# A change to a kernel

A Trainium2 kernel in raw Bass. Each change is traced through the code before it is run; then its result is given, and at the end why.

## The inputs

From the reference program:

~~~python
D_MODEL = 1024
BATCH = 1
SEQ = 256
DEPTH = 1
MLSTM_HEADS = 4
MLSTM_WIDTH = D_MODEL
MLSTM_HEAD_DIM = MLSTM_WIDTH // MLSTM_HEADS
MLSTM_CHUNK = 64
CONV_WIDTH = 4
ATTN_PATTERNS = ((128, 1), (512, 4), (2048, 16))
ATTN_GROUP_HEADS = 4
ATTN_HEAD_DIM = 128
ATTN_HEADS = ATTN_GROUP_HEADS * len(ATTN_PATTERNS)
ATTN_WIDTH = ATTN_HEADS * ATTN_HEAD_DIM
ATTN_OUT_WIDTH = ATTN_GROUP_HEADS * ATTN_HEAD_DIM
ATTN_BLOCK = 128
ALIBI_MAX_BIAS = 8.0
N_EXPERTS = 16
N_EXPERT_GROUPS = 4
EXPERTS_PER_GROUP = N_EXPERTS // N_EXPERT_GROUPS
TOP_K = 2
D_FF_EXPERT = 512
IN_SPLITS = (MLSTM_WIDTH, MLSTM_WIDTH, MLSTM_WIDTH, MLSTM_WIDTH, 2 * MLSTM_HEADS,
             ATTN_WIDTH, ATTN_WIDTH, ATTN_WIDTH, D_MODEL, D_MODEL)
IN_COLS = sum(IN_SPLITS)
EPS = 1e-6
kernel_name = "hybrid_mlstm_dilated_alibi_moe_block"
_drawn_inputs = setup_inputs
def setup_inputs(seed: int = 0) -> dict:
    key = jax.random.key(seed)
    ks = jax.random.split(key, 24)
    nrm = lambda k, shape, s: jax.random.normal(k, shape, jnp.float32) * s
    D, H = D_MODEL, MLSTM_HEADS
    i_b = nrm(ks[5], (DEPTH, H), 0.1)
    f_b = jnp.linspace(3.0, 6.0, H, dtype=jnp.float32)[None, :] + nrm(ks[6], (DEPTH, H), 0.1)
    return {
        "x": nrm(ks[0], (BATCH, SEQ, D), 1.0),
        "c": nrm(ks[1], (BATCH, D), 1.0),
        "ada_w": nrm(ks[2], (DEPTH, D, 6 * D), 0.5 * D ** -0.5),
        "ada_b": nrm(ks[3], (DEPTH, 6 * D), 0.02),
        "w_in": nrm(ks[4], (DEPTH, D, IN_COLS), D ** -0.5),
        "mlstm_conv": nrm(ks[7], (DEPTH, CONV_WIDTH, 2 * MLSTM_WIDTH), CONV_WIDTH ** -0.5),
        "mlstm_gate_b": jnp.concatenate([i_b, f_b], axis=-1),
        "mlstm_norm_g": 1.0 + nrm(ks[8], (DEPTH, MLSTM_WIDTH), 0.02),
        "w_branch_m": nrm(ks[9], (DEPTH, MLSTM_WIDTH, D), MLSTM_WIDTH ** -0.5),
        "w_branch_a": nrm(ks[10], (DEPTH, ATTN_OUT_WIDTH, D), ATTN_OUT_WIDTH ** -0.5),
        "w_out": nrm(ks[11], (DEPTH, D, D), D ** -0.5),
        "router_w": nrm(ks[12], (D, N_EXPERTS), D ** -0.5),
        "router_b": nrm(ks[13], (N_EXPERTS,), 0.01),
        "w_gate_e": nrm(ks[14], (DEPTH, N_EXPERTS, D, D_FF_EXPERT), D ** -0.5),
        "w_up_e": nrm(ks[15], (DEPTH, N_EXPERTS, D, D_FF_EXPERT), D ** -0.5),
        "w_down_e": nrm(ks[16], (DEPTH, N_EXPERTS, D_FF_EXPERT, D), D_FF_EXPERT ** -0.5),
        "norm_mix_g": 1.0 + nrm(ks[17], (DEPTH, D), 0.02),
        "norm_ffn_g": 1.0 + nrm(ks[18], (DEPTH, D), 0.02),
        "final_norm_g": 1.0 + nrm(ks[19], (D,), 0.02),
    }
def setup_inputs(seed=0):
    import zlib
    import numpy as np
    out = dict(_drawn_inputs(seed))
    spreads = {}
    factors = {'mlstm_norm_g': 8.0, 'norm_mix_g': 5.663, 'norm_ffn_g': 2.811, 'final_norm_g': 2.838}
    for name, (base, spread) in spreads.items():
        noise = np.random.default_rng([zlib.crc32(name.encode()), seed]).standard_normal(out[name].shape)
        drawn = base * np.exp(spread * noise) if base else spread * noise
        out[name] = __import__('jax').numpy.asarray(drawn.astype(out[name].dtype))
    for name, factor in factors.items():
        out[name] = (out[name] * factor).astype(out[name].dtype)
    return out
~~~

## The kernel

This version passes the check below. Parts that the changes do not touch are left out, as marked.

~~~python
import math
from contextlib import ExitStack
import concourse.bass as bass
from concourse import mybir
ALU = mybir.AluOpType
ACT = mybir.ActivationFunctionType
F32 = mybir.dt.float32
F32R = mybir.dt.float32r
I32 = mybir.dt.int32
AX_X = mybir.AxisListType.X
P = 128
D = 1024
KT = D // P
T = 256
TT = T // P
NB = 512
KB = 4
EPS = 1e-6
NEG = -1e30
MH, MD = 4, 256
AH, AD, AG = 12, 128, 3
AM = AH // AG
PATTERNS = ((128, 1), (512, 4), (2048, 16))
NE, FF = 16, 512
GROUPS, PER = 4, 4
SLOTS = 64
VISITS = T // SLOTS
RAW, RING = 4, 3
IF_AT = 4 * D
IF_N = 2 * MH
IN_GROUPS = (
# ... lines 32 to 40 left out
GROUP_LIST = IN_GROUPS + [("bm", 0, True), ("bm", NB, True), ("ba", 0, True), ("ba", NB, True),
                          ("wo", 0, False), ("wo", NB, False)]
EARLY = 3
BLOCKS = [(_g, _h * KB, _h == 0, _h == 1) for _h in range(2) for _g in range(EARLY)]
# ... lines 45 to 48 left out
LAST_BLOCK = {g: b for b, (g, _, _, end) in enumerate(BLOCKS) if end}
NBLK = len(BLOCKS)
BLK_IN = 2 * len(IN_GROUPS)
AHEAD = RING - 1
CONV_AT = {3: (0, 0), 4: (0, 1), 5: (1, 0), 6: (1, 1), 7: (2, 0), 8: (3, 0), 9: (3, 1), 10: (2, 1)}
# ... lines 54 to 80 left out
RSLOTS = 19
CHUNKS = 2 * PAIRS * 6
def near(start, kk, k):
    return slice(start + kk // k * k * P + kk % k, start + (kk // k + 1) * k * P, k)
def nearby(row):
    return row.rearrange("q (h p k) -> q h k p", p=P, k=KB)
def dealt(row):
    return row.rearrange("q (h k p) -> q h k p", p=P, k=KB)
PARTS = [(matrix, half) for matrix in ("gate", "up", "down") for half in range(2)]
NPART = len(PARTS)
def build(nc, A, out):
    with ExitStack() as ctx:
        base = (nc.sbuf_base + 63) // 64 * 64
        ctx.enter_context(nc.sbuf_tensor("arena", [P, (nc.sbuf_usable_end - base) // 4 - 32], F32))
        K = 1024
# ... lines 96 to 106 left out
        def sem(name):
            return ctx.enter_context(nc.semaphore(name))
        raw = [at(f"raw{i}", 8 * i, [P, KB, NB]) for i in range(RAW)]
        hi = [at(f"hi{i}", 32 + 8 * i, [P, KB, NB], F32R) for i in range(RING)]
        lo = [at(f"lo{i}", 56 + 8 * i, [P, KB, NB], F32R) for i in range(RING)]
# ... lines 112 to 135 left out
        x_res = at("x_res", 164, [P, TT, D])
        mod = at("mod", 172, [P, 4, D])
# ... lines 138 to 143 left out
        scratch = at("scratch", 136, [P, TT, NB])
        x_res_t = [at("x_res_t0", 188, [P, KB, T]), at("x_res_t1", 156, [P, KB, T])]
        rt = at("rt", 160, [P, 16, TT, NE])
        squares = at("squares", 162, [P, NB])
        xg_hi = at("xg_hi", 120, [P, TT, D], F32R)
        xg_lo = at("xg_lo", 128, [P, TT, D], F32R)
        xe_t = at("xe_t", 156, [P, KT, 4 * SLOTS])
        onehot = at("onehot", 136, [P, TT, 4 * SLOTS], F32R)
# ... lines 152 to 165 left out
        ident = small("ident", [P, P])
        ones = small("ones", [P, P])
# ... lines 168 to 175 left out
        slot_tab = at("slot_tab", tables_at, [P, TT, VISITS * NE + 2])
        comb_tab = at("comb_tab", tables_at + 544 / K, [P, TT, VISITS * NE + 2])
        slot_off = at("slot_off", tables_at + 1088 / K, [P, VISITS, NE])
        rw_scaled = at("rw_scaled", tables_at + 1344 / K, [P, KT, NE])
        shift_part = at("shift_part", tables_at + 1344 / K + 512 / K, [P, KT, NE])
        slot_id = bias_a[:, 0:SLOTS]
        tri_lt = bias_a[:, 128:256]
# ... lines 183 to 190 left out
        st = small("st", [P, 40])
# ... lines 192 to 202 left out
        logit_shift = small("logit_shift", [P, NE])
# ... lines 204 to 206 left out
        many = small("many", [P, 2])
        many_i = small("many_i", [P, 2], I32)
        ps = [ctx.enter_context(nc.psum_tensor(f"ps{i}", [P, 512], F32)) for i in range(8)]
# ... lines 210 to 215 left out
        hi_ready, lo_ready, block_done = sem("hi_ready"), sem("lo_ready"), sem("block_done")
        evac_act, evac_dve = sem("evac_act"), sem("evac_dve")
        consts_ready, acc_zero, ones_column = sem("consts_ready"), sem("acc_zero"), sem("ones_column")
        pick_zero, pick_ready = sem("pick_zero"), sem("pick_ready")
        pool_step, act_step, dve_step = sem("pool_step"), sem("act_step"), sem("dve_step")
        pe_side, act_side, dve_side = sem("pe_side"), sem("act_side"), sem("dve_side")
        qk_ready = sem("qk_ready")
        x_again, fin_loaded = sem("x_again"), sem("fin_loaded")
        ring_loaded = [sem(f"ring_loaded{i}") for i in range(RSLOTS)]
# ... lines 225 to 230 stand in the diff
            "sg_ready", "he_ready", "he_turned", "he_t_ready", "y_out", "y_hi_ready", "y_split"))
        moe_done, squared, last_var, last_sqrt, last_rms, out_early, out_act, out_dve, stored = (sem(n) for n in (
            "moe_done", "squared", "last_var", "last_sqrt", "last_rms", "out_early", "out_act", "out_dve", "stored"))
        order = {"pe": [], "act": [], "dve": []}
        def plan():
# ... lines 236 to 242 left out
            for s in range(NBLK):
# ... lines 244 to 300 left out
                if s == LAST_BLOCK[25]:
# ... lines 302 to 310 stand in the diff
        made = {"pe": 0, "act": 0, "dve": 0}
        def after(eng, *events):
            for e in events:
                engine, count = where[e]
                eng.wait_ge(side_sem[engine], count)
        def event(ins, name):
            engine, count = where[name]
            made[engine] += 1
            assert made[engine] == count, (name, made[engine], count)
            ins.then_inc(side_sem[engine], 1)
        def stepper(eng, s):
            count = [0]
            def step(ins):
                count[0] += 1
                ins.then_inc(s, 1)
                eng.wait_ge(s, count[0])
# ... lines 327 to 333 left out
        def evacuated(eng, g):
            e = evac_engine(g)
            groups = [x for x in range(len(GROUP_LIST)) if evac_engine(x) == e]
            if e == "dve":
                groups = conv_order + groups[len(conv_order):]
            eng.wait_ge(evac_dve if e == "dve" else evac_act, groups.index(g) + 1)
# ... lines 340 to 354 left out
        def block_source(item):
# ... lines 356 to 359 left out
            g, k0, _, _ = BLOCKS[n]
            name, c, _ = GROUP_LIST[g]
            w = {"bm": "w_branch_m", "ba": "w_branch_a", "wo": "w_out"}.get(name, "w_in")
# ... lines 363 to 368 stand in the diff
        def _(sp):
            sp.dma_start(cs[:], A["c"].rearrange("b (p k) -> (b p) k", k=KT)).then_inc(c_loaded, 16)
            sp.dma_start(x_in[:], A["x"][0].rearrange("(t p) n -> p t n", p=P)).then_inc(x_loaded, 16)
            matrices = {"gate": A["w_gate_e"][0], "up": A["w_up_e"][0], "down": A["w_down_e"][0]}
            def load(slot, p, part, e):
                matrix, half = PARTS[part]
# ... lines 375 to 413 left out
            for n in range(4, RSLOTS):
# ... lines 415 to 424 left out
                if n in (11, 12):
                    used_up(sp, ("w", NBLK - 13 + n))
# ... lines 427 to 433 stand in the diff
                load_chunk(n)
# ... lines 435 to 462 left out
        def _(pool):
# ... lines 464 to 486 left out
            pool.dma_start(gate_b[:], A["mlstm_gate_b"][0:1, :].broadcast_to([P, IF_N])).then_inc(small_loaded, 16)
# ... lines 488 to 494 stand in the diff
        @block.scalar
        def _(act):
            A_ = nc.scalar.activation
            step = stepper(act, act_step)
            def split_hi(b):
                src = raw_here(act, ("w", b))
                if b >= RING:
                    act.wait_ge(block_done, b - RING + 1)
                nc.scalar.copy(hi[b % RING][:], src[:]).then_inc(hi_ready, 1)
# ... lines 504 to 549 left out
# ... lines 550 to 557 stand in the diff
                    act.wait_ge(small_loaded, 64)
                    event(nc.scalar.copy(wif[:, :, 0:IF_N], w_if[:]), "wif_hi")
                if s in CONV_AT:
                    gq, half = CONV_AT[s]
                    act.wait_ge(block_done, LAST_BLOCK[gq] + 1)
# ... lines 563 to 663 left out
                if s in (LAST_BLOCK[23], LAST_BLOCK[24]):
                    j = s - LAST_BLOCK[23]
                    half = slice(KB * j, KB * (j + 1))
                    after(act, f"y_f32_{j}", "ffn_col")
# ... lines 668 to 675 stand in the diff
                    for t in range(TT):
# ... lines 677 to 703 stand in the diff
            def turn_out(n):
                act.wait_ge(he_turned, n + 1)
                nc.scalar.copy(he_t[:], ps[6][:].rearrange("p (k s) -> p k s", k=FF // P)).then_inc(he_t_ready, 1)
# ... lines 707 to 723 left out
            def last_norm():
# ... lines 725 to 734 left out
# ... lines 735 to 743 stand in the diff
                gate_silu(p)
                turn_out(p)
                if p % 2 and p < PAIRS - 1:
                    for kb in (0, 2):
                        act.wait_ge(gathered, 4 * (p // 2 + 1) + kb + 1)
# ... lines 749 to 770 left out
# ... lines 771 to 784 stand in the diff
# ... lines 785 to 804 left out
                V.scalar_tensor_tensor(out=dst, in0=src[:].rearrange("p k n -> p (k n)"), scalar=cs[:, k:k + 1], in1=dst,
                                       op0=ALU.mult, op1=ALU.add).then_inc(ada_done, 1)
            def inv_rms(ss, var, name):
                event(V.tensor_scalar(var, ss, 1.0 / D, EPS, ALU.mult, ALU.add), name)
            after(dve, "x_ss")
            inv_rms(st[:, 0:2], st[:, 2:4], "x_var")
# ... lines 811 to 816 stand in the diff
                    cols = slice(n * T, (n + 1) * T)
# ... lines 818 to 848 left out
# ... lines 849 to 855 stand in the diff
# ... lines 856 to 886 left out
                if end and kind == "ba":
                    j = col // NB
                    for n, bank in enumerate(banks):
                        view = sig_ga[:, 4 * j + 2 * n:4 * j + 2 * n + 2, :]
                        ins = V.tensor_tensor(view, ps[bank][:].rearrange("p (c t) -> p c t", c=2), view, ALU.mult)
                    ins.then_inc(evac_dve, 1)
# ... lines 893 to 901 stand in the diff
# ... lines 902 to 906 left out
                        for t in range(TT):
                            view = x_res[:, t, col:col + NB]
                            ins = V.tensor_tensor(view, view, scratch[:, t, :], ALU.add)
# ... lines 910 to 933 stand in the diff
                    dve.wait_ge(consts_ready, 4)
# ... lines 935 to 1039 left out
                if s == FFN_COL_AT[1]:
# ... lines 1041 to 1048 left out
                    event(V.tensor_reduce(logit_shift[:], shift_part[:].rearrange("p k n -> p n k"), AX_X, ALU.add), "shift_sum")
# ... lines 1050 to 1100 stand in the diff
            for t in range(TT):
# ... lines 1102 to 1116 stand in the diff
                        onehot[:, t, :].rearrange("p (e s) -> p e s", e=4),
# ... lines 1118 to 1128 stand in the diff
                    ins.then_inc(y_out, 1)
            def split_y(h):
                cols = slice(h * NB, (h + 1) * NB)
                V.tensor_tensor(y_lo_e[:, cols], y_e[:, cols], y_hi_e[:, cols].bitcast(F32), ALU.subtract).then_inc(y_split, 1)
# ... lines 1133 to 1141 left out
            def split_weights(parts, src, count):
# ... lines 1143 to 1162 stand in the diff
                    gate_y()
# ... lines 1164 to 1223 left out
        def _(pe):
# ... lines 1225 to 1260 left out
            def logits(t, h):
                for k in range(KB):
                    ins = mm(ps[4][:, t * NE:(t + 1) * NE], x_res_t[h][:, k, t * P:(t + 1) * P], rw_scaled[:, KB * h + k, :],
                             start=(t == 0 and h == 0 and k == 0), stop=(h == 1 and k == KB - 1), skip_group_check=True)
                return ins
            for s, (g, k0, first, end) in enumerate(BLOCKS):
# ... lines 1267 to 1289 left out
                elif channel_major:
                    for c in range(4):
# ... lines 1292 to 1301 left out
                        for k in range(KB):
                            if s == EARLY - 1 and c == 3 and k == 2:
                                mod_columns(1, 7)
                            for n, (w, x) in enumerate(((w_hi, x_hi), (w_hi, x_lo), (w_lo, x_hi))):
                                ins = mm(dst, w[:, k, cols], x[:, k0 + k, :],
                                         start=(first and c % 2 == 0 and k == 0 and n == 0),
                                         stop=(end and k == KB - 1 and n == 2), skip_group_check=True)
# ... lines 1309 to 1323 stand in the diff
                            logits(0, 0)
# ... lines 1325 to 1445 left out
                if s == LAST_BLOCK[25] + 1:
                    after(pe, "x1_0", "mod0")
                    for t in range(TT):
                        for k in range(KB):
# ... lines 1450 to 1484 stand in the diff
                    for part in parts:
                        x = (xg_hi, xg_lo)[part]
                        for t in range(TT):
                            ins = mm(dst, x[:, t, kk * P:(kk + 1) * P], onehot[:, t, 0:cols],
                                     start=(part == 0 and kk % 2 == 0 and t == 0), stop=(part == 1 and t == TT - 1),
# ... lines 1490 to 1497 stand in the diff
                        ins = mm(ps[bank][64 * s:64 * s + 64, :], xe_t[:, kk, col + s * SLOTS:col + (s + 1) * SLOTS], w[:, k, :],
                                 start=(kk == 0), stop=(kk == KT - 1))
                        if k == KB - 1:
                            ins.then_inc(chunk_used, 1)
# ... lines 1502 to 1536 left out
            def group_slots(g):
                slots = [(2 * g + e) % RSLOTS for e in range(2)]
# ... lines 1539 to 1560 stand in the diff
                pe.wait_ge(y_out, 2 * p)
# ... lines 1562 to 1568 left out
                if p:
# ... lines 1570 to 1579 stand in the diff
# ... lines 1580 to 1582 left out
                    pe.wait_ge(xe_act, 2 * q + 1)
# ... lines 1584 to 1657 left out
~~~

## The check

Each version is built for the chip and then run in the instruction-level simulator with its race detector on. The run must end, and the outputs must be finite and agree with the reference within bounds. A version can fail by a data race, a semaphore race, a deadlock, NaN or inf, wrong values, a read of memory that it has not written, or a refusal by the build. The simulator fills memory that was never written with NaN and refuses most reads of bytes that still belong to an earlier tile.

## Change 1, to the kernel above

~~~diff
--- before.py
+++ after.py
@@ -225,6 +225,7 @@
         last_loaded = [sem(f"last_loaded{e}") for e in range(2)]
         chunk_used = sem("chunk_used")
         xg_split, weights_high, weights_split = sem("xg_split"), sem("weights_high"), sem("weights_split")
+        xe_early = sem("xe_early")
         onehot_ready, slots_turned, gathered, xe_act, xe_dve, scat_ready, scattered = (sem(n) for n in (
             "onehot_ready", "slots_turned", "gathered", "xe_act", "xe_dve", "scat_ready", "scattered"))
         sg_ready, he_ready, he_turned, he_t_ready, y_out, y_hi_ready, y_split = (sem(n) for n in (
@@ -302,9 +303,11 @@
                     dve += ["x1_0"]; act.append("x1_ss0")
                 if s == LAST_BLOCK[25] + 1:
                     pe.append("x1_turn0"); act.append("x1_turned0")
-            pe += ["wo_t0", "x1_turn1_t0", "x1_turn1_t1", "logits", "bcast3", "rank_sums"]
-            act += ["x1_ss1_t0", "x1_turned1_t0", "x1_ss1_t1", "x1_turned1_t1", "x1_sqrt", "scores", "xg_hi0", "xg_hi1", "mod3"]
-            dve += ["x1_1_t0", "x1_1_t1", "x1_var", "x1_rms", "logits_all", "picked", "ranks", "many"]
+            pe += ["wo_t0", "wo_t1_0", "x1_turn1_t0", "logits0", "x1_turn1_t1", "logits1", "bcast3", "rank_sums"]
+            act += ["x1_ss1_t0", "x1_turned1_t0", "x1_sqrt0", "x1_ss1_t1_0", "x1_ss1_t1_1", "x1_turned1_t1", "x1_sqrt1", "scores",
+                    "xg_hi0_0", "xg_hi1_0", "mod3", "xg_hi0_1", "xg_hi1_1"]
+            dve += ["x1_1_t0", "x1_var0", "x1_rms0", "x1_1_t1_0", "x1_1_t1_1", "logits_all0", "x1_copied1_t1", "x1_var1", "x1_rms1",
+                    "logits_all1", "picked", "rank0", "ranks", "comb", "many"]
         plan()
         side_sem = {"pe": pe_side, "act": act_side, "dve": dve_side}
         where = {n: (e, i + 1) for e, names in order.items() for i, n in enumerate(names)}
@@ -363,6 +366,8 @@
             return A[w][0].rearrange("(k p) n -> p k n", p=P)[:, k0:k0 + KB, c:c + NB]
         def hm_bank(h, k):
             return ps[(0, 1, 4, 5)[2 * h + k // 2]][:, (k % 2) * T:(k % 2 + 1) * T]
+        def last_bank(h):
+            return (ps[3], ps[6])[h][:, 0:T]
         m_i, m_f, m_abs, m_lf, m_cum, m_ng, m_g, m_floor, m_den, m_ss, m_rec, m_tmp = range(12)
         block = ctx.enter_context(nc.Block())
         @block.sync
@@ -427,7 +432,7 @@
                 if n in (13, 15, 17):
                     sp.wait_ge(block_done, NBLK - 2 + (n - 13) // 2)
                 load_chunk(n)
-            after(sp, "logits")
+            after(sp, "logits1")
             sp.dma_start(fin_g[:], A["final_norm_g"].rearrange("(a n) -> a n", a=1).broadcast_to([P, D])).then_inc(fin_loaded, 16)
             for n in range(RSLOTS, CHUNKS - 4):
                 sp.wait_ge(chunk_used, n - RSLOTS + 1)
@@ -488,7 +493,7 @@
             pool.dma_start(rw[:].rearrange("p (h k) n -> p h (k n)", h=2), A["router_w"].rearrange("(h p k) n -> p h (k n)", h=2, p=P)).then_inc(small_loaded, 16)
             pool.dma_start(rb[:], A["router_b"].rearrange("(a n) -> a n", a=1).broadcast_to([P, NE])).then_inc(small_loaded, 16)
             after(pool, "a_prob3")
-            nc.gpsimd.iota(slot_id, pattern=[[1, SLOTS]], base=0, channel_multiplier=0,
+            nc.gpsimd.iota(slot_id, pattern=[[1, SLOTS]], base=1, channel_multiplier=0,
                            allow_small_or_imprecise_dtypes=True).then_inc(consts_ready, 1)
             nc.gpsimd.affine_select(out=tri_lt, in_=ones[:], compare_op=ALU.is_ge, fill=0.0, base=-1,
                                     pattern=[[1, P]], channel_multiplier=-1).then_inc(consts_ready, 1)
@@ -550,8 +555,10 @@
             split_first(0)
             split_hi(1)
             for s in range(NBLK):
-                if s + AHEAD < NBLK and s + AHEAD != EARLY:
+                if s + AHEAD < NBLK and s + AHEAD != EARLY and s != LAST_BLOCK[24]:
                     split_hi(s + AHEAD)
+                if s == LAST_BLOCK[23]:
+                    split_hi(LAST_BLOCK[24] + AHEAD)
                 if s == 1:
                     split_first(1)
                 if s == WIF_AT:
@@ -668,8 +675,8 @@
                     event(nc.scalar.copy(y_hi[:, half, :], sig_gm[:, half, :]), f"y_hi{j}")
                 if s == LAST_BLOCK[25]:
                     after(act, "x1_0")
-                    step(A_(squares[:], x_res[:, 0, 0:NB], ACT.Square, accum_out=st[:, 8:9]))
-                    event(A_(squares[:], x_res[:, 1, 0:NB], ACT.Square, accum_out=st[:, 9:10]), "x1_ss0")
+                    step(A_(squares[:], x_res[:, 0, 0:NB], ACT.Square, scale=1.0 / 32.0, accum_out=st[:, 8:9]))
+                    event(A_(squares[:], x_res[:, 1, 0:NB], ACT.Square, scale=1.0 / 32.0, accum_out=st[:, 9:10]), "x1_ss0")
                     A_(st[:, 30:31], st[:, 2:3], ACT.Sqrt)
                 if s == LAST_BLOCK[25] + 1:
                     after(act, "x1_turn0")
@@ -677,27 +684,40 @@
                         ins = nc.scalar.copy(x_res_t[0][:, :, t * P:(t + 1) * P],
                                              ps[4 + t][:].rearrange("p (c t) -> p c t", c=KB))
                     event(ins, "x1_turned0")
-            for t in range(TT):
-                after(act, f"x1_1_t{t}", *(("x1_ss0",) if t == 0 else ("x1_ss1_t0",)))
-                event(A_(squares[:], x_res[:, t, NB:D], ACT.Square, accum_out=st[:, 10 + t:11 + t]), f"x1_ss1_t{t}")
-                after(act, f"x1_turn1_t{t}")
-                event(nc.scalar.copy(x_res_t[1][:, :, t * P:(t + 1) * P], ps[6 + t][:].rearrange("p (c t) -> p c t", c=KB)),
-                      f"x1_turned1_t{t}")
-            after(act, "x1_var")
-            event(A_(st[:, 24:26], st[:, 24:26], ACT.Sqrt), "x1_sqrt")
-            after(act, "logits_all")
+            def x1_square(t, cols, at_st, name, *befores):
+                after(act, *befores)
+                event(A_(squares[:, 0:cols.stop - cols.start], x_res[:, t, cols], ACT.Square, scale=1.0 / 32.0,
+                         accum_out=st[:, at_st:at_st + 1]), name)
+            def x1_root(t):
+                after(act, f"x1_var{t}")
+                event(A_(st[:, 24 + t:25 + t], st[:, 24 + t:25 + t], ACT.Sqrt), f"x1_sqrt{t}")
+            x1_square(0, slice(NB, D), 10, "x1_ss1_t0", "x1_1_t0", "x1_ss0")
+            after(act, "x1_turn1_t0")
+            event(nc.scalar.copy(x_res_t[1][:, :, 0:P], ps[1][:].rearrange("p (c t) -> p c t", c=KB)), "x1_turned1_t0")
+            x1_root(0)
+            x1_square(1, slice(NB, NB + T), 11, "x1_ss1_t1_0", "x1_1_t1_0", "x1_ss1_t0")
+            x1_square(1, slice(NB + T, D), 13, "x1_ss1_t1_1", "x1_1_t1_1", "x1_ss1_t1_0")
+            after(act, "x1_turn1_t1")
+            event(nc.scalar.copy(x_res_t[1][:, 2:4, P:T], ps[7][:, 0:T].rearrange("p (c t) -> p c t", c=2)), "x1_turned1_t1")
+            x1_root(1)
+            after(act, "logits_all0", "logits_all1")
             event(A_(rt[:, 0], rt[:, 1], ACT.Sigmoid), "scores")
-            for t in range(TT):
-                event(A_(dealt(xg_hi[:, t, :]), nearby(x_res[:, t, :]), ACT.Copy, scale=st[:, 14 + t:15 + t]), f"xg_hi{t}")
+            def gather_rows(t, h):
+                cols = slice(h * NB, (h + 1) * NB)
+                event(A_(dealt(xg_hi[:, t, cols]), nearby(x_res[:, t, cols]), ACT.Copy, scale=st[:, 14 + t:15 + t]), f"xg_hi{t}_{h}")
+            gather_rows(0, 0)
+            gather_rows(1, 0)
             after(act, "bcast3")
             for n in range(2):
                 ins = nc.scalar.copy(mod[:, 3, n * NB:(n + 1) * NB], ps[6 + n][:])
             event(ins, "mod3")
-            def fill_xe(kb, cols, bank):
+            gather_rows(0, 1)
+            gather_rows(1, 1)
+            def fill_xe(kb, cols, bank, done=xe_act):
                 for kk in (2 * kb, 2 * kb + 1):
                     ins = A_(xe_t[:, kk, 0:cols], ps[bank][:, (kk % 2) * T:(kk % 2) * T + cols], ACT.Identity,
                              scale=ffn_col[:, 1, kk:kk + 1], bias=ffn_col[:, 0, kk:kk + 1])
-                ins.then_inc(xe_act, 1)
+                ins.then_inc(done, 1)
             def gate_silu(n):
                 act.wait_ge(chunk_used, 2 * (n * NPART + 2))
                 A_(sg[:], ps[4][:], ACT.Silu).then_inc(sg_ready, 1)
@@ -735,9 +755,11 @@
                 last_store(0)
                 last_scale(1)
                 last_store(1)
-            for kb in (0, 2):
+            for kb in range(3):
                 act.wait_ge(gathered, kb + 1)
-                fill_xe(kb, 4 * SLOTS, 4 + kb)
+                if kb == 2:
+                    after(act, "comb")
+                fill_xe(kb, 4 * SLOTS, 4 + kb, xe_early if kb == 1 else xe_act)
             for p in range(PAIRS):
                 if p:
                     round_y(p - 1)
@@ -771,14 +793,14 @@
         def _(dve):
             V = nc.vector
             step = stepper(dve, dve_step)
-            ramp = rt[:, 15, 0, :]
-            def split_lo(b):
+            def split_lo(b, tiles=slice(0, KB)):
                 dve.wait_ge(hi_ready, whole(b) + 1)
                 if b == 2:
                     dve.wait_ge(acc_done, 1)
                 src = raw[POS[("w", b)] % RAW]
-                V.tensor_tensor(lo[b % RING][:], src[:], hi[b % RING][:].bitcast(F32), ALU.subtract
-                                ).then_inc(lo_ready, 1)
+                ins = V.tensor_tensor(lo[b % RING][:, tiles, :], src[:, tiles, :], hi[b % RING][:, tiles, :].bitcast(F32), ALU.subtract)
+                if tiles.stop == KB:
+                    ins.then_inc(lo_ready, 1)
             def ada(a):
                 if a < ADA_FIRST:
                     dve.wait_ge(ada_landed[a], 32)
@@ -811,6 +833,9 @@
             after(dve, "x_sqrt")
             event(V.reciprocal(st[:, 6:8], st[:, 4:6]), "x_rms")
             after(dve, "c_silu")
+            def mean_square(t, first, last):
+                event(V.scalar_tensor_tensor(out=st[:, 24 + t:25 + t], in0=first, scalar=EPS, in1=last, op0=ALU.add, op1=ALU.add),
+                      f"x1_var{t}")
             def rows_out(j, bank):
                 dve.wait_ge(rows_summed, (4, 6)[j])
                 for n in range(2):
@@ -849,7 +874,7 @@
             split_lo(1)
             ada(4)
             for s in range(NBLK):
-                if s + AHEAD < NBLK and s != 1:
+                if s + AHEAD < NBLK and s not in (1, LAST_BLOCK[24]):
                     split_lo(s + AHEAD)
                 if s == 0:
                     ada(5)
@@ -893,9 +918,13 @@
                     evacuated(dve, g)
                     half = slice(KB * j, KB * (j + 1))
                     event(V.tensor_tensor(sig_gm[:, half, :], sig_gm[:, half, :], sig_ga[:, half, :], ALU.add), f"y_f32_{j}")
+                    if j == 0:
+                        split_lo(LAST_BLOCK[24] + AHEAD, slice(0, 2))
                     after(dve, f"y_hi{j}")
                     event(V.tensor_tensor(y_lo[:, half, :], sig_gm[:, half, :], y_hi[:, half, :].bitcast(F32), ALU.subtract),
                           f"y_lo{j}")
+                    if j == 0:
+                        split_lo(LAST_BLOCK[24] + AHEAD, slice(2, 4))
                 if end and kind == "wo":
                     j = col // NB
                     if j == 0:
@@ -910,24 +939,34 @@
                         event(ins, "x1_0")
                         V.memset(slot_tab[:, :, VISITS * NE:VISITS * NE + 2], -1.0)
                         V.memset(comb_tab[:, :, VISITS * NE:VISITS * NE + 2], 0.0)
-                        for j in range(NE):
-                            V.memset(ramp[:, j:j + 1], float(NE - j))
+                        V.memset(rt[:, 2], 0.0)
+                        V.memset(rt[:, 11:15], 0.0)
+                        V.memset(st[:, 12:13], 0.0)
                         for v in range(VISITS):
-                            V.memset(slot_off[:, v, :], -1.0 - v * SLOTS)
+                            V.memset(slot_off[:, v, :], -1.0 * v * SLOTS)
                     else:
-                        for t in range(TT):
-                            if t == 0:
-                                after(dve, "wo_t0")
+                        after(dve, "wo_t0")
+                        step(V.tensor_tensor(scratch[:, 0, :], ps[banks[0]][:], mod[:, 0, col:col + NB], ALU.mult))
+                        event(V.tensor_tensor(x_res[:, 0, col:col + NB], x_res[:, 0, col:col + NB], scratch[:, 0, :], ALU.add), "x1_1_t0")
+                        after(dve, "x1_ss0", "x1_ss1_t0")
+                        mean_square(0, st[:, 8:9], st[:, 10:11])
+                        after(dve, "x1_sqrt0")
+                        event(V.reciprocal(st[:, 14:15], st[:, 24:25]), "x1_rms0")
+                        for n in range(2):
+                            if n == 0:
+                                after(dve, "wo_t1_0")
                             else:
                                 dve.wait_ge(block_done, s + 1)
-                            ins = V.tensor_tensor(scratch[:, t, :], ps[banks[t]][:], mod[:, 0, col:col + NB], ALU.mult)
-                            if t == 0:
+                            cols = slice(n * T, (n + 1) * T)
+                            ins = V.tensor_tensor(scratch[:, 1, cols], last_bank(n), mod[:, 0, col + n * T:col + (n + 1) * T],
+                                                  ALU.mult)
+                            if n == 0:
                                 step(ins)
                             else:
                                 ins.then_inc(evac_dve, 1)
                                 evacuated(dve, g)
-                            view = x_res[:, t, col:col + NB]
-                            event(V.tensor_tensor(view, view, scratch[:, t, :], ALU.add), f"x1_1_t{t}")
+                            view = x_res[:, 1, col + n * T:col + (n + 1) * T]
+                            event(V.tensor_tensor(view, view, scratch[:, 1, cols], ALU.add), f"x1_1_t1_{n}")
                 if s in ADA_AT:
                     ada(ADA_AT[s])
                 if s == MASKS_AT:
@@ -1050,51 +1089,71 @@
                 if s == SHIFT_LOGIT_AT:
                     after(dve, "shift_logit")
                     event(V.tensor_copy(logit_shift[:], ps[7][:, 0:NE]), "logit_shift")
-            after(dve, "x1_ss0", "x1_ss1_t0", "x1_ss1_t1")
-            step(V.tensor_tensor(st[:, 24:26], st[:, 8:10], st[:, 10:12], ALU.add))
-            inv_rms(st[:, 24:26], st[:, 24:26], "x1_var")
-            after(dve, "x1_sqrt")
-            event(V.reciprocal(st[:, 14:16], st[:, 24:26]), "x1_rms")
-            SC, SEL, IN, T1, T2, OH1, OH2, KEY, W, PICK, R = range(11)
-            after(dve, "logits", "x1_rms", "logit_shift")
-            for t in range(TT):
-                ins = V.scalar_tensor_tensor(out=rt[:, SEL, t, :], in0=ps[4][:, t * NE:(t + 1) * NE], scalar=st[:, 14 + t:15 + t],
-                                             in1=logit_shift[:], op0=ALU.mult, op1=ALU.add)
-            event(ins, "logits_all")
+            SC, SEL, GR, T1, TOP, WINS, W, R, PICK = 0, 1, 2, 3, 4, 5, 8, 10, 9
+            def scale_logits(t):
+                after(dve, f"logits{t}", f"x1_rms{t}", "logit_shift")
+                event(V.scalar_tensor_tensor(out=rt[:, SEL, t, :], in0=ps[4][:, t * NE:(t + 1) * NE], scalar=st[:, 14 + t:15 + t],
+                                             in1=logit_shift[:], op0=ALU.mult, op1=ALU.add), f"logits_all{t}")
+            scale_logits(0)
+            after(dve, "x1_ss1_t1_0")
+            step(V.tensor_tensor(st[:, 11:12], st[:, 9:10], st[:, 11:12], ALU.add))
+            after(dve, "x1_turn1_t1")
+            event(V.tensor_copy(x_res_t[1][:, 0:2, P:T], ps[5][:, 0:T].rearrange("p (c t) -> p c t", c=2)), "x1_copied1_t1")
+            after(dve, "x1_ss1_t1_1")
+            mean_square(1, st[:, 11:12], st[:, 13:14])
+            after(dve, "x1_sqrt1")
+            event(V.reciprocal(st[:, 15:16], st[:, 25:26]), "x1_rms1")
+            scale_logits(1)
             after(dve, "scores")
             step(V.tensor_tensor(rt[:, SEL], rt[:, SC], rb[:].unsqueeze(1).broadcast_to([P, TT, NE]), ALU.add))
-            sel4 = rt[:, SEL].rearrange("p t (g j) -> p (t g) j", j=PER)
-            pairs = rt[:, 12:15].rearrange("p a t e -> p (a t e)")[:, 0:TT * GROUPS * 6].rearrange("p (g j) -> p g j", j=6)
-            n = 0
-            for apart in range(1, PER):
-                width = PER - apart
-                ins = V.tensor_tensor(pairs[:, :, n:n + width], sel4[:, :, 0:width], sel4[:, :, apart:PER], ALU.add)
-                n += width
-            step(ins)
-            gscore = rt[:, T1].rearrange("p t e -> p (t e)")[:, 0:TT * GROUPS]
-            step(V.tensor_reduce(gscore, pairs, AX_X, ALU.max))
-            def one_hot_first(src3, best, key, dst3, width, pick=ALU.is_equal):
-                step(V.tensor_reduce(best, src3, AX_X, ALU.max))
-                for t in range(TT):
-                    ins = V.scalar_tensor_tensor(out=key[:, t, :], in0=src3[:, t, :], scalar=best[:, t:t + 1],
-                                                 in1=ramp[:, 0:width], op0=ALU.is_equal, op1=ALU.mult)
+            def beats(table, values):
+                for apart in range(1, PER):
+                    n = PER - apart
+                    V.tensor_tensor(table[:, :, apart:apart + 5 * (n - 1) + 1:5], values[:, :, 0:n], values[:, :, apart:PER], ALU.is_ge)
+                    low = PER * apart
+                    ins = V.tensor_tensor(table[:, :, low:low + 5 * (n - 1) + 1:5], values[:, :, apart:PER], values[:, :, 0:n], ALU.is_gt)
                 step(ins)
-                step(V.tensor_reduce(best, key, AX_X, ALU.max))
-                step(V.tensor_tensor(dst3, key, best.unsqueeze(2).broadcast_to([P, TT, width]), pick))
-            best = st[:, 24:26]
-            gs3 = gscore.rearrange("p (t g) -> p t g", t=TT)
-            key4 = rt[:, KEY, :, 0:GROUPS]
-            out_of = rt[:, T2].rearrange("p t e -> p (t e)")[:, 0:TT * GROUPS]
-            one_hot_first(gs3, best, key4, out_of.rearrange("p (t g) -> p t g", t=TT), GROUPS, ALU.not_equal)
-            step(V.scalar_tensor_tensor(out=rt[:, IN].rearrange("p t (g j) -> p (t g) j", j=PER),
-                                        in0=out_of.unsqueeze(2).broadcast_to([P, TT * GROUPS, PER]), scalar=NEG,
-                                        in1=sel4, op0=ALU.mult, op1=ALU.add))
-            one_hot_first(rt[:, IN], best, rt[:, KEY], rt[:, OH1], NE)
-            step(V.scalar_tensor_tensor(out=rt[:, IN], in0=rt[:, OH1], scalar=2 * NEG, in1=rt[:, IN],
-                                        op0=ALU.mult, op1=ALU.add))
-            one_hot_first(rt[:, IN], best, rt[:, KEY], rt[:, OH2], NE)
-            event(V.tensor_tensor(rt[:, PICK], rt[:, OH1], rt[:, OH2], ALU.add), "picked")
-            after(dve, "picked")
+            def flat(row):
+                return rt[:, row].rearrange("p t e -> p (t e)")
+            sel4 = flat(SEL).rearrange("p (g j) -> p g j", j=PER)
+            within = rt[:, 11:15].rearrange("p a t e -> p (a t e)")
+            beats(within.rearrange("p (g m) -> p g m", m=PER * PER), sel4)
+            step(V.tensor_reduce(flat(WINS), within.rearrange("p (s i) -> p s i", i=PER), AX_X, ALU.add))
+            V.tensor_scalar(flat(TOP), flat(WINS), PER - 2.5, None, ALU.is_ge)
+            step(V.scalar_tensor_tensor(out=flat(T1), in0=flat(WINS), scalar=PER - 2.5, in1=flat(SEL), op0=ALU.is_ge, op1=ALU.mult))
+            gscore = flat(W)[:, 0:TT * GROUPS]
+            step(V.tensor_reduce(gscore, flat(T1).rearrange("p (g j) -> p g j", j=PER), AX_X, ALU.add))
+            between = flat(GR)
+            beats(between.rearrange("p (t m) -> p t m", m=GROUPS * GROUPS), gscore.rearrange("p (t g) -> p t g", g=GROUPS))
+            gwins = flat(R)[:, 0:TT * GROUPS]
+            step(V.tensor_reduce(gwins, between.rearrange("p (s i) -> p s i", i=GROUPS), AX_X, ALU.add))
+            event(V.scalar_tensor_tensor(out=flat(PICK).rearrange("p (g j) -> p g j", j=PER),
+                                         in0=gwins.unsqueeze(2).broadcast_to([P, TT * GROUPS, PER]), scalar=GROUPS - 1.5,
+                                         in1=flat(TOP).rearrange("p (g j) -> p g j", j=PER), op0=ALU.is_ge, op1=ALU.mult), "picked")
+            def low_rows(t, h):
+                view = (slice(None), t, slice(h * NB, (h + 1) * NB))
+                after(dve, f"xg_hi{t}_{h}")
+                return V.scalar_tensor_tensor(out=dealt(xg_lo[view]), in0=nearby(x_res[view]), scalar=st[:, 14 + t:15 + t],
+                                              in1=dealt(xg_hi[view].bitcast(F32)), op0=ALU.mult, op1=ALU.subtract)
+            low_rows(0, 0).then_inc(xg_split, 1)
+            after(dve, "rank_sums", "picked")
+            event(V.scalar_tensor_tensor(out=rt[:, R], in0=ps[5][:, 0:TT * NE].rearrange("p (t e) -> p t e", t=TT), scalar=1.0,
+                                         in1=rt[:, PICK], op0=ALU.add, op1=ALU.mult), "rank0")
+            after(dve, "rank0")
+            dve.wait_ge(consts_ready, 6)
+            for t in range(TT):
+                ins = V.tensor_tensor(onehot[:, t, :].rearrange("p (e s) -> p e s", e=4),
+                                      slot_id.unsqueeze(1).broadcast_to([P, 4, SLOTS]),
+                                      rt[:, R, t, 0:4].unsqueeze(2).broadcast_to([P, 4, SLOTS]), ALU.is_equal)
+            ins.then_inc(onehot_ready, 1)
+            V.tensor_reduce(many[:, 0:1], ps[5][:, TT * NE:(TT + 1) * NE], AX_X, ALU.max)
+            for t in range(TT):
+                ins = V.tensor_tensor(slot_tab[:, t, 0:VISITS * NE].rearrange("p (v e) -> p v e", e=NE),
+                                      rt[:, R, t, :].unsqueeze(1).broadcast_to([P, VISITS, NE]), slot_off[:], ALU.add)
+            event(ins, "ranks")
+            low_rows(1, 0).then_inc(xg_split, 1)
+            for t in range(TT):
+                low_rows(t, 1).then_inc(xg_split, 1)
             step(V.tensor_tensor(rt[:, W], rt[:, PICK], rt[:, SC], ALU.mult))
             step(V.tensor_reduce(st[:, 26:28], rt[:, W], AX_X, ALU.add))
             step(V.reciprocal(st[:, 28:30], st[:, 26:28]))
@@ -1102,15 +1161,8 @@
                 ins = V.tensor_scalar(comb_tab[:, t, 0:VISITS * NE].rearrange("p (v e) -> p v e", e=NE),
                                       rt[:, W, t, :].unsqueeze(1).broadcast_to([P, VISITS, NE]),
                                       st[:, 28 + t:29 + t], None, ALU.mult)
-            after(dve, "rank_sums")
-            step(V.scalar_tensor_tensor(out=rt[:, R], in0=ps[4][:, 0:TT * NE].rearrange("p (t e) -> p t e", t=TT), scalar=1.0,
-                                        in1=rt[:, PICK], op0=ALU.add, op1=ALU.mult))
-            V.tensor_reduce(many[:, 0:1], ps[4][:, TT * NE:(TT + 1) * NE], AX_X, ALU.max)
-            for t in range(TT):
-                ins = V.tensor_tensor(slot_tab[:, t, 0:VISITS * NE].rearrange("p (v e) -> p v e", e=NE),
-                                      rt[:, R, t, :].unsqueeze(1).broadcast_to([P, VISITS, NE]), slot_off[:], ALU.add)
-            event(ins, "ranks")
-            after(dve, "ranks")
+            event(ins, "comb")
+            after(dve, "ranks", "comb")
             def build_onehot(q):
                 for t in range(TT):
                     ins = V.tensor_tensor(
@@ -1118,11 +1170,11 @@
                         slot_id.unsqueeze(1).broadcast_to([P, 4, SLOTS]),
                         slot_tab[:, t, 4 * q:4 * q + 4].unsqueeze(2).broadcast_to([P, 4, SLOTS]), ALU.is_equal)
                 ins.then_inc(onehot_ready, 1)
-            def fill_xe(kb, cols, bank):
+            def fill_xe(kb, cols, bank, count=1):
                 for kk in (2 * kb, 2 * kb + 1):
                     ins = V.tensor_scalar(xe_t[:, kk, 0:cols], ps[bank][:, (kk % 2) * T:(kk % 2) * T + cols],
                                           ffn_col[:, 1, kk:kk + 1], ffn_col[:, 0, kk:kk + 1], ALU.mult, ALU.add)
-                ins.then_inc(xe_dve, 1)
+                ins.then_inc(xe_dve, count)
             def gate_y(halves=(0, 1)):
                 for h in halves:
                     ins = V.tensor_tensor(y_e[:, h * NB:(h + 1) * NB], ps[6 + h][:], mod[:, 3, h * NB:(h + 1) * NB], ALU.mult)
@@ -1143,20 +1195,10 @@
                 V.tensor_copy(parts[:, :, :, 0], src).then_inc(weights_high, 1)
                 dve.wait_ge(weights_high, count)
                 return V.tensor_tensor(parts[:, :, :, 1], src, parts[:, :, :, 0].bitcast(F32), ALU.subtract)
-            dve.wait_ge(consts_ready, 6)
-            build_onehot(0)
-            for t in range(TT):
-                after(dve, f"xg_hi{t}")
-                for h in range(2):
-                    view = (slice(None), t, slice(h * NB, (h + 1) * NB))
-                    ins = V.scalar_tensor_tensor(out=dealt(xg_lo[view]), in0=nearby(x_res[view]), scalar=st[:, 14 + t:15 + t],
-                                                 in1=dealt(xg_hi[view].bitcast(F32)), op0=ALU.mult, op1=ALU.subtract)
-                ins.then_inc(xg_split, 1)
             split_weights(weights, comb_tab[:, :, 0:NE], 1).then_inc(weights_split, 1)
             event(V.tensor_scalar(many_i[:, 0:1], many[:, 0:1], float(SLOTS), None, ALU.is_gt), "many")
-            for kb in (1, 3):
-                dve.wait_ge(gathered, kb + 1)
-                fill_xe(kb, 4 * SLOTS, 4 + kb)
+            dve.wait_ge(gathered, 4)
+            fill_xe(3, 4 * SLOTS, 7, 2)
             for p in range(PAIRS):
                 if p:
                     dve.wait_ge(chunk_used, 2 * p * NPART)
@@ -1309,15 +1351,23 @@
                 else:
                     for t in range(TT):
                         rows_t = slice(t * P, (t + 1) * P)
+                        if g == len(GROUP_LIST) - 1 and t == 1:
+                            for h in range(2):
+                                for k in range(KB):
+                                    for n, (w, x) in enumerate(((w_hi, x_hi), (w_hi, x_lo), (w_lo, x_hi))):
+                                        ins = mm(last_bank(h), x[:, k0 + k, rows_t], w[:, k, h * T:(h + 1) * T],
+                                                 start=(first and k == 0 and n == 0), stop=(end and k == KB - 1 and n == 2))
+                                if end and h == 0:
+                                    event(ins, "wo_t1_0")
+                                    after(pe, "x1_1_t0")
+                                    for c in range(KB):
+                                        tr_ins = tr(ps[1][:, c * P:(c + 1) * P], x_res[:, 0, near(NB, c, KB)], ident[:])
+                                    event(tr_ins, "x1_turn1_t0")
+                            continue
                         for k in range(KB):
                             for n, (w, x) in enumerate(((w_hi, x_hi), (w_hi, x_lo), (w_lo, x_hi))):
                                 ins = mm(ps[banks[t]][:], x[:, k0 + k, rows_t], w[:, k, :],
                                          start=(first and k == 0 and n == 0), stop=(end and k == KB - 1 and n == 2))
-                            if s == NBLK - 1 and t == 1 and k == 1:
-                                after(pe, "x1_1_t0")
-                                for c in range(KB):
-                                    tr_ins = tr(ps[6][:, c * P:(c + 1) * P], x_res[:, 0, near(NB, c, KB)], ident[:])
-                                event(tr_ins, "x1_turn1_t0")
                         if s == NBLK - 1 and t == 0:
                             event(ins, "wo_t0")
                             after(pe, "x1_turned0", "logit_shift")
@@ -1450,35 +1500,29 @@
                             ins = tr(ps[4 + t][:, k * P:(k + 1) * P], x_res[:, t, near(0, k, KB)], ident[:])
                     event(ins, "x1_turn0")
             after(pe, "x1_turned1_t0")
-            logits(0, 1)
-            after(pe, "x1_1_t1")
+            event(logits(0, 1), "logits0")
+            after(pe, "x1_1_t1_0", "x1_1_t1_1")
             for k in range(KB):
-                ins = tr(ps[7][:, k * P:(k + 1) * P], x_res[:, 1, near(NB, k, KB)], ident[:])
+                ins = tr(ps[5 + k // 2 * 2][:, k % 2 * P:(k % 2 + 1) * P], x_res[:, 1, near(NB, k, KB)], ident[:])
             event(ins, "x1_turn1_t1")
-            after(pe, "x1_turned1_t1")
-            event(logits(1, 1), "logits")
+            after(pe, "x1_copied1_t1", "x1_turned1_t1")
+            event(logits(1, 1), "logits1")
             def start_sums(t, h):
                 mm(ps[2 * t + h][:], ident[:], x_res[:, t, h * NB:(h + 1) * NB], start=True, stop=False, skip_group_check=True)
-            evacuated(pe, 26)
-            for t in range(TT):
-                for h in range(2):
-                    start_sums(t, h)
             for n in range(2):
                 ins = mm(ps[6 + n][:], ones[:], mod[:, 3, n * NB:(n + 1) * NB], start=True, stop=True)
             event(ins, "bcast3")
-            def keep_busy(n):
-                for _ in range(n):
-                    mm(ps[5][:], xg_hi[:, 0, 0:P], xg_hi[:, 0, 0:NB], start=True, stop=True)
-            after(pe, "xg_hi0")
-            keep_busy(4)
-            after(pe, "logits_all", "picked")
+            evacuated(pe, 26)
+            start_sums(0, 0)
+            after(pe, "picked")
             pe.wait_ge(consts_ready, 6)
             pick = rt[:, 9]
-            mm(ps[4][:, 0:TT * NE], tri_lt, pick, start=True, stop=False, skip_group_check=True)
-            mm(ps[4][:, NE:3 * NE], ones[:], pick[:, 0, :].unsqueeze(1).broadcast_to([P, TT, NE]), start=False, stop=False,
+            mm(ps[5][:, 0:TT * NE], tri_lt, pick, start=True, stop=False, skip_group_check=True)
+            mm(ps[5][:, NE:3 * NE], ones[:], pick[:, 0, :].unsqueeze(1).broadcast_to([P, TT, NE]), start=False, stop=False,
                skip_group_check=True)
-            event(mm(ps[4][:, TT * NE:(TT + 1) * NE], ones[:], pick[:, 1, :], start=False, stop=True, skip_group_check=True),
+            event(mm(ps[5][:, TT * NE:(TT + 1) * NE], ones[:], pick[:, 1, :], start=False, stop=True, skip_group_check=True),
                   "rank_sums")
+            start_sums(0, 1)
             def gather_part(kb, cols, bank, parts=(0, 1)):
                 for kk in (2 * kb, 2 * kb + 1):
                     dst = ps[bank][:, (kk % 2) * T:(kk % 2) * T + cols]
@@ -1490,8 +1534,8 @@
                                      skip_group_check=True)
                 if parts[-1] == 1:
                     ins.then_inc(gathered, 1)
-            def gate_or_up(bank, half, slots, col):
-                for k in range(KB):
+            def gate_or_up(bank, half, slots, col, tiles=range(KB)):
+                for k in tiles:
                     kk = KB * half + k
                     for s in range(2):
                         w = ring[slots[s]][:].rearrange("p (k n) -> p k n", k=KB)
@@ -1539,22 +1583,31 @@
                 for e in range(2):
                     pe.wait_ge(ring_loaded[slots[e]], 16 * ((2 * g + e) // RSLOTS + 1))
                 return slots
-            keep_busy(3)
-            after(pe, "xg_hi1")
+            after(pe, "xg_hi0_0", "xg_hi1_0")
             pe.wait_ge(onehot_ready, 1)
-            for kb in range(4):
-                if kb == 2:
-                    after(pe, "mod3")
+            gather_part(0, 4 * SLOTS, 4, (0,))
+            after(pe, "ranks")
+            gather_part(1, 4 * SLOTS, 5, (0,))
+            pe.wait_ge(xg_split, TT)
+            for kb in range(2):
+                gather_part(kb, 4 * SLOTS, 4 + kb, (1,))
+            after(pe, "mod3", "xg_hi0_1", "xg_hi1_1")
+            for kb in (2, 3):
                 gather_part(kb, 4 * SLOTS, 4 + kb, (0,))
-            pe.wait_ge(xg_split, TT)
-            for kb in range(4):
+            slots = group_slots(0)
+            pe.wait_ge(xe_act, 1)
+            gate_or_up(4, 0, slots, 0, (0, 1))
+            pe.wait_ge(xg_split, 2 * TT)
+            for kb in (2, 3):
                 gather_part(kb, 4 * SLOTS, 4 + kb, (1,))
+            pe.wait_ge(xe_early, 1)
+            gate_or_up(4, 0, slots, 0, (2, 3))
             for p in range(PAIRS):
                 col = (p % 2) * 2 * SLOTS
-                for half in range(2):
+                for half in range(1 if p == 0 else 0, 2):
                     if p % 2 == 0:
-                        pe.wait_ge(xe_act, 2 * (p // 2) + (half + 1 if p == 0 else 2))
-                        pe.wait_ge(xe_dve, 2 * (p // 2) + (half + 1 if p == 0 else 2))
+                        pe.wait_ge(xe_act, 2 * (p // 2) + 2)
+                        pe.wait_ge(xe_dve, 2 * (p // 2) + 2)
                     else:
                         pe.wait_ge(sg_ready, p)
                     gate_or_up(4, half, group_slots(p * NPART + half), col)
@@ -1570,10 +1623,14 @@
                     pe.wait_ge(y_split, 2 * p)
                     pe.wait_ge(scat_ready, p)
                     scatter((p - 1) % 2, 0)
+                else:
+                    start_sums(1, 0)
                 pe.wait_ge(he_ready, p + 1)
                 turn_he()
                 if p:
                     scatter((p - 1) % 2, 1)
+                else:
+                    start_sums(1, 1)
                 if p % 2 and p < PAIRS - 1:
                     q = p // 2 + 1
                     pe.wait_ge(onehot_ready, q + 1)
~~~

### Trace

1. The hunks in order.
- Adds semaphore `xe_early`.
- `plan()` gets split tail names.
- `last_bank(h)` gives ps[3], ps[6] columns 0:256.
- The `fin_g` load waits for `logits1`.
- `slot_id` starts at 1.
- ACT moves one `split_hi` forward.
- Squares get `scale=1/32`.
- The ACT tail is split by row tile and half; `fill_xe` gets `done`.
- `split_lo` takes `tiles`; `mean_square` is new; y_lo is interleaved with it.
- The memsets change (rt rows 2 and 11:15, st 12, slot_off); the last wo evacuation is split.
- The router is rewritten over rt; rank sums move to ps[5].
- `build_onehot(0)`, the xg_lo work and the fills are rearranged, with `xe_dve` +2.
- PE: g=26, t=1 uses `last_bank`; turns use ps[1], ps[5], ps[7]; `start_sums`, gathers and the first gate are spread out.

2. Do event orders equal the lists?
- PE issues wo_t0, wo_t1_0, x1_turn1_t0, logits0, x1_turn1_t1, logits1, bcast3, rank_sums.
- ACT issues ss1_t0, turned1_t0, sqrt0, ss1_t1_0, ss1_t1_1, turned1_t1, sqrt1, scores, xg_hi0_0, xg_hi1_0, mod3, xg_hi0_1, xg_hi1_1.
- DVE issues x1_1_t0, var0, rms0, x1_1_t1_0, x1_1_t1_1, logits_all0, copied, var1, rms1, logits_all1, picked, rank0, ranks, comb, many.
All three match the lists, so the assertion in `event` holds.

3. Which blocks move? The input columns without the gates are 10752 = 21 groups, so bm is 21, 22; ba 23, 24; wo 25, 26. ba has 512 rows, hence one block each, which fits `j = s - LAST_BLOCK[23]`. That gives LAST_BLOCK[23]=46, [24]=47, [25]=49 and NBLK=52. At s=46 ACT does split_hi(48), then split_hi(49), whose wait is block_done >= 47, so block 46 is done. Slot 49%3=1 was block 46's. PE's block 46 needs hi and lo 46, split at s=44. DVE at s=46 does lo 48, y_f32_0, lo 49 tiles 0:2, waits for y_hi0, then does y_lo0, lo 49 tiles 2:4. ACT's split_hi(49) stands before its wait on y_f32_0, so there is no cycle in the printed lines. `lo_ready` rises only when `tiles.stop == KB`, on a strict FIFO engine (the Trainium skill, VectorE queue), and both s=47 calls are skipped. hi and lo counts stay sequential.

4. Is the last wo evacuation a cycle? PE: t=0 gives wo_t0, then h=0 gives wo_t1_0, then it waits for x1_1_t0 (DVE needs only wo_t0) and turns. DVE then needs ss1_t0 and sqrt0; ACT's sqrt0 needs x1_turn1_t0 and x1_var0. Neither needs h=1. PE continues with h=1, whose last `ins` is the mm. This closes.

5. Are the banks free? ps[6] and ps[3] are first written at block 50. The bank table and PE's first-block wait are left out. If group 26 owns (2,3), ps[3] is its own old t=1 bank, and ps[1] belonged to group 25, read before x1_1_t0. If it owned (0,1), ps[3] would be group 25's bank and the hidden wait would matter. EARLY=3 groups on six banks followed by alternation would give 26 banks (2,3), but the lines do not print this. The last earlier reader of ps[6] is also hidden. This remains a risk.

6. Later banks. Turn t1 writes ps[5] (k 0,1) and ps[7] (k 2,3). ps[5]'s reader is covered by `x1_turned0`, ps[7]'s by `logit_shift`. DVE and ACT read different banks. `logits(1,1)` writes ps[4] after x1_copied1_t1, which follows logits_all0, the DVE read of ps[4]. bcast3 writes ps[6], ps[7] after x1_1_t1_1 and x1_turned1_t1. Rank sums write ps[5] after the copy; gather kb=1 writes it after `ranks`, beyond the `many` reduction. gather kb=2,3 waits `mod3`. All are ordered.

7. Are the sums right? (1/32)^2 = 1/1024, so st8+EPS+st10 is the mean for t=0. For t=1, st11 = st9+st11 under `step`, then st13 is added. `squares` writes chain through their own events. The results equal the old inv_rms output, rounding aside.

8. Does the router pick the same? In `beats`, index apart+5m is row m, column m+apart with >=; index 4*apart+5m is row m+apart, column m with >. For apart=1, the slices are 1:12:5 and 4:15:5; for 3, 3:4 and 12:13. Diagonals come from the memsets of rt rows 2 and 11 to 14. Wins >= 1.5 means top two; group wins >= 2.5 means first; ties go low as before. rt[:,11:15] holds 128 values = 8 groups times 16. `R` as gwins is overwritten only after `picked`. Who owned rt's bytes at s=49 is hidden, though row 15 was already written there.

9. Slot numbers. R is rank+1 or 0. With slot_id 1..64 and offset -64v, rank 0 hits slot 0 at v=0, rank 64 hits slot 0 at v=1, unpicked gives 0 or less, and padding -1 misses. Consistent, and onehot(0) from R equals visit 0.

10. Does xe_t overlap live data? xe_t begins at 156 KiB, 1 KiB per kk. kk 0..3 cover x_res_t1, read last by logits1, before any gather. kk 4,5 cover rt at 160..162: ACT waits `comb` at kb=2, the last rt reader. kk 6,7 cover squares, whose ACT writers precede `scores`, before `gathered` 4. onehot over scratch is DVE on both sides, and DVE waits for its own `rank0`, issued after the last use of scratch, before it writes onehot. Closed by `after(act, "comb")`.

11. Counts. xg_split goes 1, 2, 3, 4; PE waits 2 then 4, and kk 0..3 need only the first half columns. gathered goes 1,2,3,4. xe_act: kb=0 gives 1, kb=2 gives 2; xe_early 1; xe_dve 2 in one increment. The gate's tiles 0,1 wait xe_act 1, which also frees ps[4]; tiles 2,3 wait xe_early. chunk_used reaches 4 after half 1, as gate_silu asks. The Trainium skill's overview says compute semaphores increment by 1, so `then_inc(xe_dve, 2)` is a question; nothing printed shows the builder refusing it, and the value waited is reached once, without another incrementer in between.

12. `start_sums(1,0)` and `(1,1)` run at p=0 in ps[2], ps[3], before the scatter at p=1, and evacuated(26) precedes both. x_res must live longer; buffers overlaying it are hidden. fin_g waits for logits1, the last reader of x_res_t.

13. Weighing: no printed line gives a fault. The riskiest new access is PE writing ps[3] and ps[6] in block 50 against earlier readers; next is the +2 increment. The riskiest overlap, xe_t over rt, is closed by the wait on `comb`. The forecast is a pass, with a data race as the main alternative.

Verdict before the run: it passes the check (chance of passing: 77 in 100).

### Result

The version passed the check. It also gave the right result on a Trainium2 chip.

## Why change 1 passed

A near version failed with a data race:

~~~text
RaceCondition: Single-core race (core 0)
READ(st_153) without proper synchronization with prior op WRITE(st_153) which is Activation instruction #219, but this READ is only synchronized with Activation instructions through #218.
Prior Instruction I-1147 : ACT Activation wait:S[act_side]>=65 out=[dt.float32@squares_116_set:[[512, 128], [1, 256]], dt.float32@st_153_set+11:[[40, 128], [1, 1]]] in=[dt.float32@x_res_90_set+1536:[[2048, 128], [1, 256]], 0, 0.03125, 0] func=ActivationFunctionType.Square  update:S[act_side]++1
[cut]
~~~

From that version to this one:

~~~diff
--- before.py
+++ after.py
@@ -699,5 +699,5 @@
             x1_square(1, slice(NB + T, D), 13, "x1_ss1_t1_1", "x1_1_t1_1", "x1_ss1_t1_0")
             after(act, "x1_turn1_t1")
-            event(nc.scalar.copy(x_res_t[1][:, 2:4, P:T], ps[7][:, T:2 * T].rearrange("p (c t) -> p c t", c=2)), "x1_turned1_t1")
+            event(nc.scalar.copy(x_res_t[1][:, 2:4, P:T], ps[7][:, 0:T].rearrange("p (c t) -> p c t", c=2)), "x1_turned1_t1")
             x1_root(1)
             after(act, "logits_all0", "logits_all1")
@@ -1096,7 +1096,8 @@
                                              in1=logit_shift[:], op0=ALU.mult, op1=ALU.add), f"logits_all{t}")
             scale_logits(0)
+            after(dve, "x1_ss1_t1_0")
             step(V.tensor_tensor(st[:, 11:12], st[:, 9:10], st[:, 11:12], ALU.add))
             after(dve, "x1_turn1_t1")
-            event(V.tensor_copy(x_res_t[1][:, 0:2, P:T], ps[7][:, 0:T].rearrange("p (c t) -> p c t", c=2)), "x1_copied1_t1")
+            event(V.tensor_copy(x_res_t[1][:, 0:2, P:T], ps[5][:, 0:T].rearrange("p (c t) -> p c t", c=2)), "x1_copied1_t1")
             after(dve, "x1_ss1_t1_1")
             mean_square(1, st[:, 11:12], st[:, 13:14])
@@ -1503,5 +1504,5 @@
             after(pe, "x1_1_t1_0", "x1_1_t1_1")
             for k in range(KB):
-                ins = tr(ps[7][:, k * P:(k + 1) * P], x_res[:, 1, near(NB, k, KB)], ident[:])
+                ins = tr(ps[5 + k // 2 * 2][:, k % 2 * P:(k % 2 + 1) * P], x_res[:, 1, near(NB, k, KB)], ident[:])
             event(ins, "x1_turn1_t1")
             after(pe, "x1_copied1_t1", "x1_turned1_t1")
~~~

The easiest place to break is the in-place sum `step(V.tensor_tensor(st[:, 11:12], st[:, 9:10], st[:, 11:12], ALU.add))`. ScalarE writes `st[:, 11:12]` as the accumulator output of "x1_ss1_t1_0". The line that keeps the sum right is `after(dve, "x1_ss1_t1_0")` directly before it.

The near version lacks that line. Its message names a WRITE of `st_153` at column 11, from `x_res_90_set+1536` (row tile 1, columns 512 to 767) over 256 elements with scale 0.03125. That is exactly this square.

The last ScalarE result VectorE had waited for was "x1_sqrt0", through "x1_rms0". In the `act` list it stands just before "x1_ss1_t1_0", which fits "only synchronized with Activation instructions through #218". "logits0" adds only the older "x1_turned1_t0". The message does not print the reader, but the sum is the likely one. The rule, that a cross-engine read must be ordered after its write, comes from the message and from the Trainium skill's overview on independent engines.

The same hunk moves VectorE's turned copy from `ps[7]` to `ps[5]`, while ScalarE reads `ps[7]`. The Trainium skill's PSUM page counts two engines reading one bank and quadrant as a collision. The message does not report that pair.

The other reuses also hold: `after(act, "comb")` guards `rt` under `xe_t`, and "ranks" guards `ps[5]`.

The trace in hindsight. The forecast was right. Steps 6, 10 and 11 carried it: banks, the overlay of `xe_t`, and the semaphore counts all recount correctly. 

Step 7 recounts `st11 = st9+st11` but never names the wait on "x1_ss1_t1_0", the order the near version broke, so the main risk was left open. Step 6 did cover the other difference, noting that VectorE and ScalarE read different banks.

Step 5 guessed at the bank table and at hidden readers of `ps[6]`. Steps 8 and 12 also rested on left-out lines. The simulator run found no race there on this program.

The `xe_dve` increment of 2, doubted in step 11 from the skill's overview, was accepted by the build, and the separate chip run gave the right result.

To carry over. When a reduction is split into partial accumulators written by one engine and summed by another, check that each partial is covered by a wait before the sum, on its own event or a later one of the writer. A wait on the event just before it in the writer's order does not cover it.
